# A change to a kernel

A Trainium2 kernel in raw Bass. Each change is traced through the code before it is run; then its result is given, and at the end why.

## The inputs

From the reference program:

~~~python
D_MODEL = 1024
BATCH = 1
SEQ = 256
DEPTH = 2
BLOCK = 128
EPS = 1e-6
NEG = -1e30
MLA_HEADS = 8
MLA_Q_RANK = 256
MLA_KV_RANK = 128
MLA_NOPE = 64
MLA_ROPE = 32
MLA_V = 64
MLA_WIDTH = MLA_HEADS * MLA_V
ROPE_THETA = 10000.0
SWA_HEADS = 8
SWA_KV_HEADS = 2
SWA_GROUP = SWA_HEADS // SWA_KV_HEADS
SWA_HEAD_DIM = 64
SWA_WINDOW = 128
SWA_WIDTH = SWA_HEADS * SWA_HEAD_DIM
SWA_KV_WIDTH = SWA_KV_HEADS * SWA_HEAD_DIM
DIFF_HEADS = 4
DIFF_HEAD_DIM = 64
DIFF_WIDTH = DIFF_HEADS * 2 * DIFF_HEAD_DIM
REL_BUCKETS = 32
REL_MAX_DIST = 128
REL_HEADS = SWA_HEADS + DIFF_HEADS
N_BRANCH = 3
IN_SPLITS = (MLA_Q_RANK, MLA_KV_RANK, MLA_ROPE, MLA_WIDTH,
             SWA_WIDTH, SWA_KV_WIDTH, SWA_KV_WIDTH, SWA_WIDTH,
             DIFF_WIDTH, DIFF_WIDTH, DIFF_WIDTH, DIFF_WIDTH,
             N_BRANCH * D_MODEL)
IN_COLS = sum(IN_SPLITS)
N_EVEN = (DEPTH + 1) // 2
N_ODD = DEPTH // 2
LRU_WIDTH = D_MODEL // 2
LRU_BLOCKS = 8
LRU_BLOCK = LRU_WIDTH // LRU_BLOCKS
TOP_K = 2
def setup_inputs(seed=0):
    out = dict(first_inputs(seed))
    for name, value in second_inputs(seed + 1).items():
        if name != "x":
            out[name + "_2"] = value
    return out
def setup_inputs(seed=0):
    import zlib
    import numpy as np
    out = dict(_drawn_inputs(seed))
    spreads = {}
    factors = {'g_q': 4.65,
     'sink': 8.0,
     'norm_mix_2': 2.936,
     'norm_ffn_2': 2.77,
     'norm_final_2': 8.11,
     'ev_ga_b_2': 8.0,
     'ev_gx_b_2': 8.0,
     'ev_f_b_2': 15.131,
     'od_gate_b_2': 5.156,
     'od_head_norm_2': 4.667}
    for name, (base, spread) in spreads.items():
        noise = np.random.default_rng([zlib.crc32(name.encode()), seed]).standard_normal(out[name].shape)
        drawn = base * np.exp(spread * noise) if base else spread * noise
        out[name] = __import__('jax').numpy.asarray(drawn.astype(out[name].dtype))
    for name, factor in factors.items():
        out[name] = (out[name] * factor).astype(out[name].dtype)
    return out
~~~

## The kernel

This version passes the check below. Parts that the changes do not touch are left out, as marked.

~~~python
from contextlib import ExitStack
import numpy as np
import concourse.bass as bass
from concourse import mybir
F32 = mybir.dt.float32
F32R = mybir.dt.float32r
I32 = mybir.dt.int32
U32 = mybir.dt.uint32
ALU = mybir.AluOpType
ACT = mybir.ActivationFunctionType
AX_X = mybir.AxisListType.X
P = 128
# ... lines 13 to 18 left out
def shape_constants(S):
# ... lines 20 to 47 left out
    before = (j < i)
    flip = np.eye(P)[::-1]
    iota = np.tile(np.arange(P)[None, :], (P, 1))
# ... lines 51 to 56 left out
        self.known, self.counts = known, {}
    def tick(self, sem, *step, by=1):
        self.counts[sem.name] = self.counts.get(sem.name, 0) + by
        self.counts[(sem.name, *step)] = self.counts[sem.name]
        return by
    def when(self, sem, *step):
        return self.known.get((sem.name, *step), 1)
def two_blocks(nc, A, C, out, known):
    _, S, D = A["x"].shape
    L = A["w_in"].shape[0]
    KD, NT = D // P, S // P
    FF = A["ev_ffn_w1_2"].shape[2]
    NE, _, FE = A["od_exp_w1_2"].shape[1:]
    SLOT, RING = 2048, 6
    ticks = Ticks(known)
    tick, when = ticks.tick, ticks.when
    ctx = ExitStack()
    dense = ExitStack()
    def sb(name, *shape, dt=F32, within=ctx):
        t = within.enter_context(nc.sbuf_tensor(name, [P, int(np.prod(shape))], dt))[:, :]
        return split(t, *shape)
# ... lines 78 to 83 left out
    def sem(name):
        return ctx.enter_context(nc.semaphore(name))
# ... lines 86 to 90 left out
    BLK = 512
    EHALF, ERING = KD * BLK // 2, 14
    POOL = EHALF * ERING
    PIECE, PIECES = KD * P, 4
# ... lines 95 to 114 left out
    ident = sb("ident", P)
# ... lines 116 to 119 left out
    with ExitStack() as under:
        sb("below_slots", 2 * NT * P, within=under)
        slots = sb("slots", S, dt=F32R, within=under)
# ... lines 123 to 125 left out
    ring = sb("ring", RING * SLOT, within=dense)
    sq_flat = sb("sq", KD * S, within=dense)
    probs = split(sq_flat, 4, NT, S)
    sq = split(sq_flat, KD, S)
    sbias = sb("sbias", 2 * NT * S, within=dense)
    probsT = sb("probsT", 2, NT, S, within=dense)
    sbias = split(sbias, 2, NT, S)
# ... lines 133 to 140 stand in the diff
    h_tok = sb("h_tok", NT, D)
    acc = h.rearrange("p a b -> p (a b)").rearrange("p (t d) -> p t d", t=NT)
    norm_row = pool[:, 0:D]
    rstd_flat = rstd.rearrange("p a b -> p (a b)")
    pick_tok, gate_tok = split(rstd_flat[:, 0:NT * P], NT, P), split(rstd_flat[:, NT * P:2 * NT * P], NT, P)
    gate_sink = rstd_flat[:, 3 * NT * P:4 * NT * P]
    before, iota = mean[256], mean[128]
    flat = place(3 * KD * S)
    gates = split(flat, 24, S)
# ... lines 150 to 204 left out
    ERING_FIRST = 8
# ... lines 206 to 212 left out
    bank = [ctx.enter_context(nc.psum_tensor(f"bank{i}", [P, 512], F32))[:, :] for i in range(8)]
# ... lines 214 to 226 left out
    def vec(name, i, n=1):
        a = vec_at[name] + i
        return vecs[:, a:a + n]
# ... lines 230 to 242 left out
    fb, eps = few(1), few(1)
    halfb, nsp = few(8), few(4)
    lru_s, lru_p = few(4), few(4)
    MAXI = NE + 3
    assert 2 * S < 4 * (P + 1)
    route = split(few(16 * 8), 16, 8)
    item_pos, item_gate = split(few(NT * (MAXI + 1)), NT, MAXI + 1), split(few(NT * (MAXI + 1)), NT, MAXI + 1)
    item_expert, item_count = few(MAXI + 1), few(1)
    slot_gate = few(1)
    second_id = few(MAXI - NE)
    rtok = few(8)
    ssum = few(2)
# ... lines 255 to 260 left out
    consts_set, rows_ready = sem("consts_set"), sem("rows_ready")
    psum_ready = sem("psum_ready")
    act_step, dve_step, ada_step = sem("act_step"), sem("dve_step"), sem("ada_step")
    weighted_step = sem("weighted_step")
    x_ready, h_ready, sq_ready, rstd_ready = sem("x_ready"), sem("h_ready"), sem("sq_ready"), sem("rstd_ready")
# ... lines 266 to 268 left out
    piece_hi_ready, piece_ready = sem("piece_hi_ready"), sem("piece_ready")
# ... lines 270 to 284 left out
    route_ready, route_act = sem("route_ready"), sem("route_act")
    tok_ready, loaded_norm = sem("tok_ready"), sem("loaded_norm")
    pos_ready = sem("pos_ready")
    item_products, item_scalar, item_vector = sem("item_products"), sem("item_scalar"), sem("item_vector")
    expert_loaded = [sem(f"expert_loaded{i}") for i in range(ERING)]
    last_scalar, last_products, last_vector = sem("last_scalar"), sem("last_products"), sem("last_vector")
    stored = sem("stored")
    stream = []
    where = {}
    loaded_at = []
    def item(key, src, shape=None, copies=None):
        n = len(stream)
        where[key] = n
        shape = shape or tuple(src.shape[1:])
        assert int(np.prod(shape)) <= SLOT
        at = (n % RING) * SLOT
# ... lines 301 to 319 left out
    for l in range(L):
# ... lines 321 to 328 left out
        for key, a, b in edges:
            if key in ("qb", "zb"):
                for i in range(2):
                    src = cols("w_in", l, a, b)
# ... lines 333 to 391 left out
    first = {}
# ... lines 393 to 402 left out
        at = (where[key] % RING) * SLOT
# ... lines 404 to 414 left out
    piece_no = {pc: n for n, pc in enumerate(pieces)}
# ... lines 416 to 422 left out
    written, freed_at = {}, {}
    def wrote(*key):
        tick(psum_ready, *key)
        return 1
    def psum(eng, *key):
        eng.wait_ge(psum_ready, when(psum_ready, *key))
        return bank[known.get(("bank", *key), 0)]
# ... lines 430 to 444 left out
    SCALE = {"a": float(HEAD + ROPE) ** -0.5, "b": HEAD ** -0.5, "c": HEAD ** -0.5, "f": HEAD ** -0.5}
# ... lines 446 to 452 left out
    for blk in range(NBLK + 1):
# ... lines 454 to 457 left out
    NH = len(halves)
    assert NH % 3 == 0 and NH % ERING == 0
    nth = {hf: q for q, hf in enumerate(halves)}
    NORM_AT = NH - ERING_FIRST
    def ring_slot(q):
        n = (q + ERING_FIRST) % ERING
        return expert_ring[:, EHALF * n:EHALF * n + EHALF]
# ... lines 465 to 474 left out
    def span(sem):
        return when(sem, "end") - when(sem, "begin") if known else 0
    def at(sem, i, *step, items=0):
        return i * span(sem) + (when(sem, *step) + items * span(sem))
# ... lines 479 to 481 left out
    def _(pe):
        order = {"gemm": [0, 1, 2, 3], "attn": [4, 5, 6, 7], "acc": [4, 5, 6, 7]}
        turn = {"gemm": 0, "attn": 0}
        busy = {}
        def claim(group, key, freed_by, *step):
            n = order[group][turn[group] % 4]
            turn[group] += 1
            if n in busy:
                pe.wait_ge(busy[n][0], busy[n][1])
            busy[n] = (freed_by, when(freed_by, *step))
            ticks.counts[("bank", *key)] = n
            return bank[n]
# ... lines 494 to 499 left out
        def chunk(key, group, freed_by, step, K, left, right, cols=S, rows=P, base=0, fresh=None):
# ... lines 501 to 507 left out
        def mean_square(key, n, scale, tile=sq, first=0):
# ... lines 509 to 564 left out
                        upper_used[first[tile] + j] = ticks.counts["psum_ready"]
# ... lines 566 to 978 left out
        def chunk_scores(p):
            b = claim("gemm", ("gs", p), gscore_ready, p)
            for n in range(4):
                hd, tok = 2 * p + n // 2, slice(P * (n % 2), P * (n % 2) + P)
# ... lines 983 to 994 left out
        def head_outputs(hd):
            b = claim("attn", ("go", hd), gla_act, "o", hd)
            pe.wait_ge(gscore_ready, when(gscore_ready, hd // 2))
            for t in range(NT):
                for e in range(2):
# ... lines 1000 to 1002 left out
                    for n in range(max(2 * t, 1), 2 * t + 2):
                        pe.wait_ge(gstate_ready, when(gstate_ready, hd // 2, n - 1))
                        tok = slice(S * e + 64 * n, S * e + 64 * n + 64)
# ... lines 1006 to 1040 left out
        router = take("router")
        logits = []
        def token_logits(c):
            if c == 0:
                logits.append(claim("attn", ("logitsT",), route_ready, "logits"))
            pe.wait_ge(weighted_step, when(weighted_step, "odout", c))
# ... lines 1047 to 1049 left out
            if c == KD - 1:
                m.then_inc(psum_ready, wrote("logitsT"))
                release("router")
        for i in range(4):
            w = take("odout", i)
            for j in range(2):
# ... lines 1056 to 1060 left out
                m.then_inc(psum_ready, wrote("odout", 2 * i + j))
                if i + j > 0:
                    mean_square_part(("ffn", 1), 2 * i + j - 1, "attn")
                    token_logits(2 * i + j - 1)
            release("odout", i)
# ... lines 1066 to 1081 stand in the diff
        for t in range(NT):
            m = nc.tensor.matmul(b[:, 8 * t:8 * t + 8], before, route[:, 14 + t], start=True, stop=(t == 0))
            if t == 1:
                m = nc.tensor.matmul(b[:, 8:16], ones_sb, route[:, 14], start=False, stop=True)
# ... lines 1086 to 1094 stand in the diff
        def gather(turned=None):
            for g, n in enumerate((FREE, 2)):
                if turned:
                    pe.wait_ge(turned, when(turned, "h", NT - 1, g))
                for c in range(4):
                    for t in range(NT):
                        m = nc.tensor.matmul(bank[n][:, P * c:P * c + P], h_tok[:, t, P * (4 * g + c):P * (4 * g + c) + P],
                                             pick_tok[:, t], start=(t == 0), stop=(t == NT - 1))
                yield g, m
        def scatter():
            for r, n in enumerate(SC):
                t, half = divmod(r, 2)
                for part in (y_hi, y_lo):
# ... lines 1108 to 1139 stand in the diff
                    m = nc.tensor.transpose(bank[TB][:, P * c:P * c + P], hid[:, P * c:P * c + P], ident)
                m.then_inc(item_products, tick(item_products, "turned", blk))
            def down(blk):
                pe.wait_ge(item_vector, at(item_vector, i, "hT", blk))
                for half in range(2):
                    q = nth[2, blk, half]
                    hi, lo = weights(q, 2)
                    for k in range(2):
                        c = 2 * half + k
                        for n in range(2):
                            col = slice(512 * n, 512 * n + 512)
# ... lines 1151 to 1173 stand in the diff
                if blk > 0:
                    down(blk - 1)
            pe.wait_ge(item_scalar, at(item_scalar, i, "gateT"))
            pe.wait_ge(item_vector, at(item_vector, i, "pick"))
            for g, m in gather():
                m.then_inc(item_products, tick(item_products, "gather", g))
# ... lines 1180 to 1185 stand in the diff
            m.then_inc(last_products, tick(last_products, r))
    @block.scalar
    def _(act):
        def fetch(s, dst, src, **how):
            act.dma_start(dst, src, **how).then_inc(s, tick(s, by=16))
        for dst, ap, n, end in rows:
            base = end - n if dst is rowsA else end - n - NA
            fetch(loaded_rows, dst[base:base + n, :], ap)
        ticks.counts[("loaded_rows", "all")] = ticks.counts["loaded_rows"]
        act.wait_ge(consts_set, when(consts_set, "eps"))
        act.wait_ge(vecs_ready, when(vecs_ready, "all"))
        nc.scalar.activation(c_t, vec("c", 0, 8), ACT.Tanh, scale=0.5).then_inc(act_step, tick(act_step, "c"))
# ... lines 1198 to 1203 left out
        def squares(key, n, src, ready, behind=lambda k: None):
            for k in range(n):
                act.wait_ge(*ready(k))
                nc.scalar.activation(sq[:, k], src[:, k], ACT.Square).then_inc(sq_ready, tick(sq_ready, *key, k))
                behind(k)
# ... lines 1209 to 1216 left out
        def piece_upper(n):
# ... lines 1218 to 1223 left out
            src = piece_source(n)
# ... lines 1225 to 1253 left out
        def root_table():
            nc.scalar.activation(ssum[:, 0:1], eps, ACT.Sqrt, bias=eps)
        def copy_out(key, dst, n=S):
# ... lines 1257 to 1261 left out
        def exps(u):
# ... lines 1263 to 1265 left out
            src = bank[known.get(("bank", "s", br, l, i), 0)] if br == "a" else None
            for t in range(NT):
                s = src[:, S * t:S * t + S] if br == "a" else sbias[:, n % 2, t]
                m = nc.scalar.activation(probs[:, n % 4, t], s, ACT.Exp, bias=nmx[:, n % 4, t:t + 1],
                                         scale=SCALE["a"] if br == "a" else 1.0, accum_out=den[:, n % 4, t:t + 1])
# ... lines 1271 to 1476 left out
        def lru_gate(g, c):
            b = psum(act, "lru", g, c)
            nc.scalar.activation((rg, ig)[g][:, c], b[:, 0:S], ACT.Tanh, scale=0.5,
                                 bias=halfb[:, 4 * g + c:4 * g + c + 1]).then_inc(lru_act, tick(lru_act, "gate", g, c))
# ... lines 1481 to 1511 left out
        nc.scalar.activation(ug, ug, ACT.Sqrt, scale=-1.0).then_inc(lru_act, tick(lru_act, "root"))
# ... lines 1513 to 1548 left out
        EVOUT, UP = piece_no[("evout", 0), 0], piece_no[("f1", 0), 0]
        root_table()
        squares(("ffn", 0), KD, x, lambda k: (x_ready, when(x_ready, "evout", k)),
                behind=lambda k: k < KD - 1 and piece_upper(EVOUT + k + PIECES))
# ... lines 1553 to 1589 left out
        def head_decays(hd):
# ... lines 1591 to 1595 left out
            for n in range(CHUNKS):
                nc.scalar.activation(kstate[:, hd, 64 * n:64 * n + 64], glog[:, hd, 64 * n:64 * n + 64], ACT.Exp,
                                     scale=-1.0, bias=glog[:, hd, 64 * n + 63:64 * n + 64])\
# ... lines 1599 to 1606 left out
        nc.scalar.activation(kintra, kintra, ACT.Exp, scale=-1.0).then_inc(gla_act, tick(gla_act, "exp"))
# ... lines 1608 to 1625 left out
        def head_out(hd):
            b = psum(act, "go", hd)
            m = nc.scalar.activation(sq[:, 2 * hd:2 * hd + 2].rearrange("p a b -> p (a b)"), b, ACT.Square)
            for e in range(2):
                by = tick(sq_ready, "gla", hd, e)
# ... lines 1631 to 1642 left out
        head_out(2)
        head_out(3)
        gate_out(4)
        gate_out(5)
# ... lines 1647 to 1654 stand in the diff
        fetch(loaded_moe, iota, C["iota"])
# ... lines 1656 to 1687 stand in the diff
                        act.wait_ge(item_products, at(item_products, i, "half", nth[3, n, 1]))
                        nc.scalar.activation(hid, bank[2 * (n % 2)], ACT.Silu)\
                            .then_inc(item_scalar, tick(item_scalar, "silu", n))
                    elif step == "hT":
                        act.wait_ge(item_products, at(item_products, i, "turned", n))
                        nc.scalar.activation(hT_hi.rearrange("p a b -> p (a b)"), bank[6], ACT.Copy)\
                            .then_inc(item_scalar, tick(item_scalar, "hT", n))
                    elif step == "gateT":
                        act.wait_ge(item_products, at(item_products, i, "gateT"))
                        nc.scalar.activation(gate_sink, bank[7][:, 0:S], ACT.Copy, accum_out=slot_gate)\
                            .then_inc(item_scalar, tick(item_scalar, "gateT"))
                    elif step == "xe":
# ... lines 1700 to 1708 stand in the diff
                .then_inc(last_scalar, tick(last_scalar, "square", t))
        act.wait_ge(last_scalar, when(last_scalar, "square", NT - 1))
        nc.scalar.activation(ssum, ssum, ACT.Sqrt, scale=1.0 / D, bias=eps).then_inc(last_scalar, tick(last_scalar, "root"))
    @block.vector
    def _(dve):
        V = nc.vector
        def link(m):
            m.then_inc(dve_step, tick(dve_step))
            dve.wait_ge(dve_step, ticks.counts["dve_step"])
        def bank_of(*key):
            return bank[known.get(("bank", *key), 0)]
        V.memset(fb, 0.0).then_inc(consts_set, tick(consts_set, "fb"))
        V.memset(ones_sb, 1.0).then_inc(consts_set, tick(consts_set, "ones"))
        V.memset(eps, EPS).then_inc(consts_set, tick(consts_set, "eps"))
        for n in mean:
            V.memset(mean[n], 1.0 / n).then_inc(consts_set, tick(consts_set, "mean"))
        def modulation_step(l, i, k):
# ... lines 1726 to 1733 left out
            else:
                dve.wait_ge(ada_step, ticks.counts["ada_step"])
# ... lines 1736 to 1805 left out
        def lower(*tiles):
            for tile, j in tiles:
# ... lines 1808 to 1811 left out
                src, dst = upper_source(n)
# ... lines 1813 to 1816 left out
        def stats(u):
# ... lines 1818 to 1820 left out
            src = b.rearrange("p (t k) -> p t k", t=NT)
            if br != "a":
                for t in range(NT):
                    bias = table[:, i if br == "b" else 8 + i // 2, P * (1 - t):P * (1 - t) + S]
# ... lines 1825 to 1827 left out
                src = sbias[:, n % 2]
# ... lines 1829 to 2094 left out
        def residual(*key, weights, behind=lambda c: None):
            for c in range(KD):
                b = psum(dve, *key, c)
                V.tensor_tensor(x[:, c], b[:, 0:S], x[:, c], ALU.add).then_inc(x_ready, tick(x_ready, *key, c))
                behind(c)
                weighted(weights(c), c, *key)
# ... lines 2101 to 2191 left out
        EVOUT, UP = piece_no[("evout", 0), 0], piece_no[("f1", 0), 0]
        residual("evout", weights=lambda c: vec("norm_ffn_2", c),
                 behind=lambda c: c < KD - 1 and piece_lower(EVOUT + c + PIECES))
# ... lines 2195 to 2298 left out
        inverse_tokens("gla", 1, first=4, n=4)
        gated(6)
        head_norm(2)
        head_gate(2)
        head_norm(3)
# ... lines 2304 to 2313 stand in the diff
        for t in range(NT):
            V.tensor_scalar(route[:, t, 0:8], b[:, 8 * t:8 * t + 8], rtok[:, t:t + 1], None, ALU.mult)\
                .then_inc(route_ready, tick(route_ready, "logits"))
        dve.wait_ge(route_ready, when(route_ready, "logits"))
        top, ids, mix = route[:, 2:4], route[:, 6:8], route[:, 8:10]
# ... lines 2319 to 2322 left out
        for t in range(NT):
            m = V.max_index(route[:, 4 + t, 0:8].bitcast(U32), top[:, t], route[:, t, 0:8])
        V.tensor_tensor(mix[:, :, 0:1], top[:, :, 1:2], top[:, :, 0:1], ALU.subtract)\
            .then_inc(route_ready, tick(route_ready, "diff"))
        r = spread_root("ffn", 1)[:, 0:S]
# ... lines 2328 to 2334 stand in the diff
            V.tensor_scalar(one[:, t], iota8, ids[:, t, 0:1], None, ALU.is_equal)
            m = V.tensor_scalar(other[:, t], iota8, ids[:, t, 1:2], None, ALU.is_equal)
        link(m)
        V.tensor_tensor(chosen, one, other, ALU.add).then_inc(route_ready, tick(route_ready, "chosen"))
        dve.wait_ge(route_ready, when(route_ready, "chosen"))
# ... lines 2340 to 2355 left out
        for t in range(NT):
            m = V.tensor_scalar(pick_tok[:, t], iota, item_pos[:, t, 0:1], None, ALU.is_equal)
        m.then_inc(route_ready, tick(route_ready, "picked"))
        second, rank, part = route[:, 0], route[:, 1], route[:, 5:11].rearrange("p (j t) e -> p j t e", t=NT)
        mine, number = route[:, 2:5], route[:, 11:14]
        V.tensor_scalar(second, b[:, 16:24], float(P), None, ALU.is_gt)\
            .then_inc(pos_ready, tick(pos_ready, "all"))
        dve.wait_ge(pos_ready, when(pos_ready, "all"))
# ... lines 2364 to 2369 stand in the diff
            m = V.scalar_tensor_tensor(mine[:, j], rank, float(j), second, ALU.is_equal, ALU.mult)
        link(m)
        each = [P, MAXI - NE, NE]
        for t in range(NT):
            m = V.scalar_tensor_tensor(part[:, :, t], item_pos[:, t, 0:NE].unsqueeze(1).broadcast_to(each), float(-P),
# ... lines 2375 to 2379 left out
        for t in range(NT):
            m = V.tensor_tensor(part[:, :, t], item_gate[:, t, 0:NE].unsqueeze(1).broadcast_to(each), mine, ALU.mult)
        link(m)
        for t in range(NT):
            m = V.tensor_reduce(item_gate[:, t, NE:MAXI], part[:, :, t], AX_X, ALU.add)
        link(m)
        link(V.tensor_tensor(number, iota8.unsqueeze(1).broadcast_to(each), mine, ALU.mult))
        link(V.tensor_reduce(second_id, number, AX_X, ALU.add))
# ... lines 2388 to 2405 stand in the diff
            V.tensor_tensor(a, bank[(2, 3, 6, 7)[r]], a, ALU.add).then_inc(sem, tick(sem, "add", r))
        def lower_results(sem, wait):
            for n in range(2):
                dve.wait_ge(*wait(n))
                half = slice(512 * n, 512 * n + 512)
# ... lines 2411 to 2430 stand in the diff
                                        hT_hi.rearrange("p a b -> p (a b)").bitcast(F32), ALU.subtract)\
                            .then_inc(item_vector, tick(item_vector, "hT", n))
                    elif step == "y":
                        lower_results(item_vector, lambda n: (item_scalar, at(item_scalar, i, "y", n)))
                    elif step == "gateT":
# ... lines 2436 to 2447 stand in the diff
                        m = V.tensor_tensor(xe_lo[:, 4 * n:4 * n + 4].rearrange("p a b -> p (a b)"), bank[GB[n]],
                                            xe_hi[:, 4 * n:4 * n + 4].rearrange("p a b -> p (a b)").bitcast(F32),
# ... lines 2450 to 2455 stand in the diff
            dve.wait_ge(last_products, when(last_products, r))
            add(r, last_vector)
        dve.wait_ge(last_scalar, when(last_scalar, "root"))
        V.reciprocal(ssum, ssum).then_inc(last_vector, tick(last_vector, "rstd"))
# ... lines 2460 to 2480 left out
        freed_at[n] = (flog_spread, ticks.counts["flog_spread"])
# ... lines 2482 to 2485 left out
        for step in range(3):
# ... lines 2487 to 2502 left out
    def _(sp):
        sp.dma_start(ident, C["ident"]).then_inc(ident_in, tick(ident_in, "all", by=16))
        sp.dma_start(xin, A["x"][0].rearrange("(t p) d -> p t d", p=P)).then_inc(x_in, tick(x_in, "x", by=16))
        w13 = {w: A[f"od_exp_w{w}_2"].rearrange("l e (a k p) f -> (l e) a p k f", a=2, p=P) for w in (1, 3)}
        w2 = A["od_exp_w2_2"].rearrange("l e (a k p) n -> (l e) a p k n", k=2, p=P)
        def load(e, q):
            w, blk, half = halves[q]
            dst = ring_slot(q)
            if w == 2:
                src, dst = w2[e, 2 * blk + half], split(dst, 2, D)
            else:
                src, dst = w13[w][e, half][:, :, BLK * blk:BLK * blk + BLK], split(dst, 4, BLK)
            sp.dma_start(dst, src).then_inc(expert_loaded[q % ERING], 16)
        for n, (_, copies) in enumerate(stream):
            if n >= RING:
                sp.wait_ge(*freed_at[n - RING])
            for tile, src in copies:
                sp.dma_start(tile, src).then_inc(slot_loaded[n % RING], 16)
        sp.wait_ge(psum_ready, when(psum_ready, "gg", KD - 1))
        for q in range(ERING - 2):
            load(0, q)
        sp.wait_ge(psum_ready, when(psum_ready, "odout", KD - 1))
        for q in range(ERING - 2, ERING):
            load(0, q)
        sp.wait_ge(route_ready, when(route_ready, "items"))
        count = sp.value_load(item_count[0:1, 0:1].bitcast(I32), min_val=NE, max_val=MAXI)
        def expert(i):
            return sp.value_load(item_expert[0:1, bass.ds(i, 1)].bitcast(I32), min_val=0, max_val=NE - 1)
# ... lines 2531 to 2546 stand in the diff
            sp.dma_start(out[0, P * t:P * t + P, :], acc[:, t]).then_inc(stored, tick(stored, by=16))
        sp.wait_ge(stored, ticks.counts["stored"])
    ctx.close()
    return ticks.counts
# ... lines 2551 to 2556 left out
def kernel(**inputs):
# ... lines 2558 to 2562 left out
    for _ in range(3):
        nc = bacc.Bacc("TRN2", target_bir_lowering=False, num_devices=1)
        A = {n: nc.dram_tensor(f"in_{n}", a.shape, mybir.dt.from_np(a.dtype), kind="ExternalInput").ap()
# ... lines 2566 to 2572 left out
~~~

## The check

Each version is built for the chip and then run in the instruction-level simulator with its race detector on. The run must end, and the outputs must be finite and agree with the reference within bounds. A version can fail by a data race, a semaphore race, a deadlock, NaN or inf, wrong values, a read of memory that it has not written, or a refusal by the build. The simulator fills memory that was never written with NaN and refuses most reads of bytes that still belong to an earlier tile. The race detector takes semaphore waits and drains, with what follows from them, as order. Queue order serves between TensorE's matmuls and transposes, except in the row-tile case below; on another engine it does not order a compute instruction's write after an earlier compute instruction's read, whatever the distance. It also counts as data races, when nothing orders them, two engines on one PSUM bank and 32-partition quadrant, reads included; two matmuls from different row tiles of one tiling mode into one bank and quadrant; and two Pool instructions in which different Q7 cores both read or both write the same 16 partitions, the cores being counted from each operand's start partition. A wait on an engine's compute instruction covers its earlier compute instructions. Most reads of SBUF or PSUM bytes last written under another tensor's name are refused, padding included.

## Change 1, to the kernel above

~~~diff
--- before.py
+++ after.py
@@ -133,8 +133,9 @@
     tmp = sb("tmp", 2, S, within=dense)
     h_upper2 = sb("h_upper2", KD // 2, S, dt=F32R, within=dense)
     dense.close()
-    w_hi = [sb(f"w_hi{i}", EHALF, dt=F32R) for i in range(3)]
-    w_lo = [sb(f"w_lo{i}", EHALF, dt=F32R) for i in range(3)]
+    w_hi, w_lo = [None] * 3, [None] * 3
+    for i in (1, 2, 0):
+        w_hi[i], w_lo[i] = sb(f"w_hi{i}", EHALF, dt=F32R), sb(f"w_lo{i}", EHALF, dt=F32R)
     xe_hi, xe_lo = sb("xe_hi", KD, P, dt=F32R), sb("xe_lo", KD, P, dt=F32R)
     hT_hi, hT_lo = sb("hT_hi", 4, P, dt=F32R), sb("hT_lo", 4, P, dt=F32R)
     hid = sb("hid", BLK)
@@ -1066,16 +1067,13 @@
         mean_square_part(("ffn", 1), KD - 1, "attn")
         token_logits(KD - 1)
         spread(("ffn", 1), 0, NT, h_ready, "ffn", 1, KD - 1)
-        def turn_rows(name, src, t, g):
-            b = claim("attn", (name + "tok", t, g), tok_ready, name, t, g)
-            for c in range(4):
-                if name == "h":
-                    pe.wait_ge(h_ready, when(h_ready, "ffn", 1, 4 * g + c))
-                m = nc.tensor.transpose(b[:, P * c:P * c + P], src[:, 4 * g + c, P * t:P * t + P], ident)
-            m.then_inc(psum_ready, wrote(name + "tok", t, g))
         for g in range(2):
+            pe.wait_ge(h_ready, when(h_ready, "ffn", 1, 4 * g + 3))
             for t in range(NT):
-                turn_rows("h", h, t, g)
+                b = claim("attn", ("htok", t, g), tok_ready, "h", t, g)
+                for c in range(4):
+                    m = nc.tensor.transpose(b[:, P * c:P * c + P], h[:, 4 * g + c, P * t:P * t + P], ident)
+                m.then_inc(psum_ready, wrote("htok", t, g))
         pe.wait_ge(loaded_moe, when(loaded_moe, "all"))
         pe.wait_ge(route_ready, when(route_ready, "chosen"))
         b = claim("gemm", ("pos",), pos_ready, "all")
@@ -1086,9 +1084,10 @@
         for t in range(NT):
             m = nc.tensor.matmul(b[:, 16:24], ones_sb, route[:, 14 + t], start=(t == 0), stop=(t == 1))
         m.then_inc(psum_ready, wrote("pos"))
-        for g in range(2):
-            for t in range(NT):
-                turn_rows("x", x, t, g)
+        def wait_banks(*banks):
+            for n in banks:
+                if n in busy:
+                    pe.wait_ge(*busy.pop(n))
         UP = [(0, 1), (2, 3)]
         Y, TB, FREE = (4, 5), 6, 7
         SC = (2, 3, 6, 7)
@@ -1108,32 +1107,37 @@
                     m = nc.tensor.matmul(bank[n], slots[:, P * t:P * t + P], part[:, 512 * half:512 * half + 512],
                                          start=part is y_hi, stop=part is y_lo)
                 yield r, m
-        pe.wait_ge(consts_set, when(consts_set, "hid"))
-        for n in Y:
-            pe.wait_ge(*busy[n])
-            m = nc.tensor.matmul(bank[n], hid[:, 0:P], hid, start=True, stop=True)
-        m.then_inc(item_products, tick(item_products, by=max(span(item_products), 1)))
-        ticks.counts[("item_products", "begin")] = ticks.counts["item_products"]
-        for n in range(8):
-            if n in busy:
-                pe.wait_ge(*busy[n])
+        wait_banks(FREE, 2)
         pe.wait_ge(route_ready, when(route_ready, "picked"))
         for g, m in gather(tok_ready):
             m.then_inc(psum_ready, wrote("gather", g))
-        pe.wait_ge(route_ready, when(route_ready, "items"))
-        count = pe.value_load(item_count[0:1, 0:1].bitcast(I32), min_val=NE, max_val=MAXI)
-        with pe.Fori(0, count) as i:
+        wait_banks(3, 4, 5, 6)
+        for n, (g, t) in zip((3, 4, 5, 6), ((0, 0), (0, 1), (1, 0), (1, 1))):
+            for c in range(4):
+                m = nc.tensor.transpose(bank[n][:, P * c:P * c + P], x[:, 4 * g + c, P * t:P * t + P], ident)
+                if n == 3 and c == 0:
+                    m.then_inc(item_products, tick(item_products, by=max(span(item_products), 1)))
+            m.then_inc(psum_ready, wrote("xtok", t, g))
+            ticks.counts[("bank", "xtok", t, g)] = n
+        wait_banks(0, 1)
+        def expert_item(i, first=False):
+            owed = [0]
+            def count_product(m, *step):
+                m.then_inc(item_products, tick(item_products, *step) + owed.pop())
+                owed.append(0)
             def weights(q, a):
                 pe.wait_ge(item_vector, at(item_vector, i, "lo", q))
                 return [split(w[q % 3], a, EHALF // a) for w in (w_hi, w_lo)]
             def up(blk, w, b):
                 for half in range(2):
                     q = nth[w, blk, half]
+                    if first and q < 2:
+                        pe.wait_ge(route_ready, when(route_ready, "xe_lo", half))
                     hi, lo = weights(q, 4)
                     for k in range(4):
                         c = 4 * half + k
                         m = product(b, (xe_hi[:, c], xe_lo[:, c]), (hi[:, k], lo[:, k]), c == 0, c == KD - 1)
-                    m.then_inc(item_products, tick(item_products, "half", q))
+                    count_product(m, "half", q)
             def turn_hidden(blk):
                 pe.wait_ge(item_vector, at(item_vector, i, "hid", blk))
                 for c in range(4):
@@ -1151,23 +1155,33 @@
                             m = product(bank[Y[n]], (hT_hi[:, c], hT_lo[:, c]), (hi[:, k, col], lo[:, k, col]),
                                         blk == 0 and c == 0, blk == NBLK - 1 and c == 3)
                     m.then_inc(item_products, tick(item_products, "half", q))
-            pe.wait_ge(item_vector, at(item_vector, i, "xe", items=-1))
+            if not first:
+                pe.wait_ge(item_vector, at(item_vector, i, "xe", items=-1))
             for blk in range(NBLK):
                 b1, b3 = UP[blk % 2]
-                if blk == 1:
+                if blk == 1 and first:
+                    for g in range(2):
+                        for t in range(NT):
+                            pe.wait_ge(tok_ready, when(tok_ready, "x", t, g))
+                if blk == 1 and not first:
                     pe.wait_ge(item_vector, at(item_vector, i, "add", 0))
                 up(blk, 1, bank[b1])
-                if blk == 1:
+                if blk == 1 and not first:
                     pe.wait_ge(item_vector, at(item_vector, i, "add", 2))
                 if blk > 0:
                     turn_hidden(blk - 1)
                 up(blk, 3, bank[b3])
-                if blk == 0:
+                if blk == 0 and first:
+                    owed[0] = sum(tick(item_products, "scatter", r) for r in range(4))
+                elif blk == 0:
                     pe.wait_ge(item_vector, at(item_vector, i, "y"))
                     for r, m in scatter():
                         m.then_inc(item_products, tick(item_products, "scatter", r))
                 if blk == 1:
-                    pe.wait_ge(item_vector, at(item_vector, i, "add", 3))
+                    if first:
+                        pe.wait_ge(route_ready, when(route_ready, "gates"))
+                    else:
+                        pe.wait_ge(item_vector, at(item_vector, i, "add", 3))
                     for t in range(NT):
                         m = nc.tensor.transpose(bank[FREE][:, P * t:P * t + P], gate_tok[:, t], ident)
                     m.then_inc(item_products, tick(item_products, "gateT"))
@@ -1180,6 +1194,12 @@
                 if g == 0:
                     turn_hidden(NBLK - 1)
             down(NBLK - 1)
+        expert_item(-1, first=True)
+        pe.wait_ge(route_ready, when(route_ready, "items"))
+        count = pe.value_load(item_count[0:1, 0:1].bitcast(I32), min_val=NE, max_val=MAXI)
+        ticks.counts[("item_products", "begin")] = ticks.counts["item_products"]
+        with pe.Fori(0, count - 1) as i:
+            expert_item(i)
         ticks.counts[("item_products", "end")] = ticks.counts["item_products"]
         pe.wait_ge(last_vector, when(last_vector, "y"))
         for r, m in scatter():
@@ -1647,8 +1667,20 @@
         token_root("gla", 1, first=4, n=4)
         gate_out(6)
         gate_out(7)
-        root_table()
-        squares(("ffn", 1), KD, x, lambda k: (x_ready, when(x_ready, "odout", k)))
+        nc.scalar.activation(ssum[:, 0:1], eps, ACT.Sqrt, bias=eps)\
+            .then_inc(item_scalar, tick(item_scalar, by=max(span(item_scalar), 1)))
+        def piece_of_expert(i, q, *freed, more=0):
+            act.wait_ge(expert_loaded[q % ERING], i * (16 * NH // ERING) + 16 * (NH // ERING + q // ERING + 1))
+            for s, value in freed:
+                act.wait_ge(s, value)
+            nc.scalar.activation(w_hi[q % 3], ring_slot(q), ACT.Copy)\
+                .then_inc(item_scalar, tick(item_scalar, "hi", q) + more)
+        def first_pieces(k):
+            if k == 3:
+                piece_of_expert(-1, 0, (piece_ready, when(piece_ready, piece_no[("gg3",), 1])), freed_at[where["odout", 0]])
+            if k == 5:
+                piece_of_expert(-1, 1, freed_at[where["odout", 2]])
+        squares(("ffn", 1), KD, x, lambda k: (x_ready, when(x_ready, "odout", k)), behind=first_pieces)
         token_root("ffn", 1)
         act.wait_ge(psum_ready, when(psum_ready, "ms", "ffn", 1))
         fetch(loaded_moe, before, C["before"])
@@ -1656,32 +1688,37 @@
         ticks.counts[("loaded_moe", "all")] = ticks.counts["loaded_moe"]
         act.wait_ge(route_ready, when(route_ready, "diff"))
         nc.scalar.activation(route[:, 8:10, 1:2], route[:, 8:10, 0:1], ACT.Exp).then_inc(route_act, tick(route_act, "exp"))
-        for name, dst in (("h", h_tok), ("x", acc)):
-            for g in range(2):
-                for t in range(NT):
-                    b = psum(act, name + "tok", t, g)
-                    nc.scalar.activation(dst[:, t, 512 * g:512 * g + 512], b, ACT.Copy)\
-                        .then_inc(tok_ready, tick(tok_ready, name, t, g))
+        def token_copy(name, dst, t, g):
+            b = psum(act, name + "tok", t, g)
+            nc.scalar.activation(dst[:, t, 512 * g:512 * g + 512], b, ACT.Copy).then_inc(tok_ready, tick(tok_ready, name, t, g))
         GB = (7, 2)
-        nc.scalar.activation(slot_gate, eps, ACT.Copy, scale=0.0)\
-            .then_inc(item_scalar, tick(item_scalar, by=max(span(item_scalar), 1)))
-        ticks.counts[("item_scalar", "begin")] = ticks.counts["item_scalar"]
-        act.wait_ge(route_ready, when(route_ready, "items"))
-        count = act.value_load(item_count[0:1, 0:1].bitcast(I32), min_val=NE, max_val=MAXI)
+        for g in range(2):
+            for t in range(NT):
+                token_copy("h", h_tok, t, g)
+        for g in range(2):
+            psum(act, "gather", g)
+            nc.scalar.activation(xe_hi[:, 4 * g:4 * g + 4].rearrange("p a b -> p (a b)"), bank[GB[g]], ACT.Copy)\
+                .then_inc(tok_ready, tick(tok_ready, "xe_hi", g))
+        for g in range(2):
+            for t in range(NT):
+                token_copy("x", acc, t, g)
         def copy_results(sem, wait, *step):
             act.wait_ge(*wait)
             for n in range(2):
                 nc.scalar.activation(y_hi[:, 512 * n:512 * n + 512], bank[4 + n], ACT.Copy, scale=slot_gate)\
                     .then_inc(sem, tick(sem, *step, n))
-        with act.Fori(0, count) as i:
+        def expert_item(i, first=False):
             for q, (w, blk, half) in enumerate(halves):
-                act.wait_ge(expert_loaded[q % ERING], i * (16 * NH // ERING) + 16 * (q // ERING + 1))
-                act.wait_ge(item_products, at(item_products, i, "half", q - 3) if q >= 3 else
-                            at(item_products, i, "half", q - 3 + NH, items=-1))
-                nc.scalar.activation(w_hi[q % 3], ring_slot(q), ACT.Copy)\
-                    .then_inc(item_scalar, tick(item_scalar, "hi", q))
+                if first and q == 2:
+                    piece_of_expert(i, q, freed_at[where["router",]], more=2)
+                elif q > 2 or not first:
+                    piece_of_expert(i, q, (item_products, at(item_products, i, "half", q - 3) if q >= 3 else
+                                           at(item_products, i, "half", q - 3 + NH, items=-1)))
                 for step, n in after(q):
-                    if step == "y":
+                    if step == "y" and first:
+                        for half in range(2):
+                            tick(item_scalar, "y", half)
+                    elif step == "y":
                         act.wait_ge(item_scalar, at(item_scalar, i, "gateT", items=-1))
                         copy_results(item_scalar, (item_products, at(item_products, i, "half", NH - 1, items=-1)), "y")
                     elif step == "hid":
@@ -1700,9 +1737,15 @@
                         act.wait_ge(item_products, at(item_products, i, "gather", n))
                         nc.scalar.activation(xe_hi[:, 4 * n:4 * n + 4].rearrange("p a b -> p (a b)"), bank[GB[n]],
                                              ACT.Copy).then_inc(item_scalar, tick(item_scalar, "xe", n))
+        expert_item(-1, first=True)
+        act.wait_ge(route_ready, when(route_ready, "items"))
+        count = act.value_load(item_count[0:1, 0:1].bitcast(I32), min_val=NE, max_val=MAXI)
+        ticks.counts[("item_scalar", "begin")] = ticks.counts["item_scalar"]
+        with act.Fori(0, count - 1) as i:
+            expert_item(i)
         ticks.counts[("item_scalar", "end")] = ticks.counts["item_scalar"]
-        act.wait_ge(item_scalar, at(item_scalar, count, "gateT", items=-1))
-        copy_results(last_scalar, (item_products, at(item_products, count, "half", NH - 1, items=-1)), "y")
+        act.wait_ge(item_scalar, at(item_scalar, count, "gateT", items=-2))
+        copy_results(last_scalar, (item_products, at(item_products, count, "half", NH - 1, items=-2)), "y")
         for t in range(NT):
             act.wait_ge(last_vector, when(last_vector, "add", 2 * t + 1))
             nc.scalar.activation(h_tok[:, t], acc[:, t], ACT.Square, accum_out=ssum[:, t:t + 1])\
@@ -2304,10 +2347,15 @@
         gated(7)
         head_gate(3)
         V.memset(item_gate[:, :, NE:], 0.0)
-        V.memset(item_pos[:, :, NE:], -1.0)
+        V.memset(item_pos[:, :, NE:], -1.0).then_inc(item_vector, tick(item_vector, by=max(span(item_vector), 1)))
         V.tensor_copy(item_expert[:, 0:NE].bitcast(I32), iota8)
         V.memset(item_expert[:, NE:].bitcast(I32), 0).then_inc(route_ready, tick(route_ready, "cleared"))
-        residual("odout", weights=lambda c: vec("norm_ffn_2", 8 + c))
+        def expert_lower(i, q, more=0):
+            dve.wait_ge(item_scalar, at(item_scalar, i, "hi", q))
+            V.tensor_tensor(w_lo[q % 3], ring_slot(q), w_hi[q % 3].bitcast(F32), ALU.subtract)\
+                .then_inc(item_vector, tick(item_vector, "lo", q) + more)
+        residual("odout", weights=lambda c: vec("norm_ffn_2", 8 + c),
+                 behind=lambda c: c in (4, 6) and expert_lower(-1, c // 2 - 2))
         inverse_tokens("ffn", 1)
         b = psum(dve, "logitsT")
         dve.wait_ge(rstd_ready, when(rstd_ready, "ffn", 1))
@@ -2328,7 +2376,6 @@
         dve.wait_ge(weighted_step, ticks.counts["weighted_step"])
         for c in range(0, KD, 2):
             V.tensor_tensor(h[:, c:c + 2], h[:, c:c + 2], twice(r), ALU.mult).then_inc(h_ready, two(h_ready, "ffn", 1, c))
-        V.memset(hid, 0.0).then_inc(consts_set, tick(consts_set, "hid"))
         dve.wait_ge(route_ready, when(route_ready, "diff"))
         link(V.tensor_copy(ids[:, :, 0:2], route[:, 4:6, 0:2].bitcast(U32)))
         for t in range(NT):
@@ -2364,6 +2411,12 @@
         link(V.tensor_tensor_scan(rank, ones_sb[:, 0:8], second, 0.0, ALU.mult, ALU.add))
         link(V.tensor_scalar(part[:, 0, 0, 0:1], rank[:, 7:8], float(NE), None, ALU.add))
         V.tensor_copy(item_count.bitcast(I32), part[:, 0, 0, 0:1]).then_inc(route_ready, tick(route_ready, "items"))
+        GB = (7, 2)
+        for g in range(2):
+            dve.wait_ge(tok_ready, when(tok_ready, "xe_hi", g))
+            V.tensor_tensor(xe_lo[:, 4 * g:4 * g + 4].rearrange("p a b -> p (a b)"), bank[GB[g]],
+                            xe_hi[:, 4 * g:4 * g + 4].rearrange("p a b -> p (a b)").bitcast(F32), ALU.subtract)\
+                .then_inc(route_ready, tick(route_ready, "xe_lo", g))
         dve.wait_ge(route_ready, when(route_ready, "items"))
         link(V.tensor_tensor(rank, rank, second, ALU.subtract))
         for j in range(MAXI - NE):
@@ -2388,18 +2441,7 @@
         link(V.tensor_copy(item_expert[:, NE:MAXI].bitcast(I32), second_id))
         for t in range(NT):
             m = V.tensor_scalar(gate_tok[:, t], iota, item_pos[:, t, 0:1], item_gate[:, t, 0:1], ALU.is_equal, ALU.mult)
-        link(m)
-        link(V.tensor_scalar(slots, gate_tok.rearrange("p a b -> p (a b)"), 2.0, None, ALU.is_gt))
-        GB = (7, 2)
-        for g in range(2):
-            part_hi, part_lo = (t[:, 4 * g:4 * g + 4].rearrange("p a b -> p (a b)") for t in (xe_hi, xe_lo))
-            psum(dve, "gather", g)
-            link(V.tensor_copy(part_hi, bank[GB[g]]))
-            m = V.tensor_tensor(part_lo, bank[GB[g]], part_hi.bitcast(F32), ALU.subtract)
-        m.then_inc(item_vector, tick(item_vector, by=max(span(item_vector), 1)))
-        ticks.counts[("item_vector", "begin")] = ticks.counts["item_vector"]
-        dve.wait_ge(tok_ready, when(tok_ready, "x", NT - 1, 1))
-        count = dve.value_load(item_count[0:1, 0:1].bitcast(I32), min_val=NE, max_val=MAXI)
+        m.then_inc(route_ready, tick(route_ready, "gates"))
         def add(r, sem):
             t, half = divmod(r, 2)
             a = acc[:, t, 512 * half:512 * half + 512]
@@ -2411,20 +2453,25 @@
                 m = V.scalar_tensor_tensor(y_lo[:, half], bank[4 + n], slot_gate, y_hi[:, half].bitcast(F32), ALU.mult,
                                            ALU.subtract)
             m.then_inc(sem, tick(sem, "y"))
-        with dve.Fori(0, count) as i:
+        def expert_item(i, first=False):
             for q, (w, blk, half) in enumerate(halves):
-                dve.wait_ge(item_scalar, at(item_scalar, i, "hi", q))
-                V.tensor_tensor(w_lo[q % 3], ring_slot(q),
-                                w_hi[q % 3].bitcast(F32), ALU.subtract).then_inc(item_vector, tick(item_vector, "lo", q))
+                if q > 1 or not first:
+                    expert_lower(i, q, more=int(first and q == 2))
+                owed = 0
                 for step, n in after(q):
-                    if step == "add":
+                    if step == "add" and first:
+                        owed = sum(tick(item_vector, "add", r) for r in range(4))
+                    elif step == "y" and first:
+                        tick(item_vector, "y")
+                    elif step == "add":
                         for r in range(4):
                             dve.wait_ge(item_products, at(item_products, i, "scatter", r))
                             add(r, item_vector)
                     elif step == "hid":
                         dve.wait_ge(item_scalar, at(item_scalar, i, "silu", n))
                         V.tensor_tensor(hid, hid, bank[2 * (n % 2) + 1], ALU.mult)\
-                            .then_inc(item_vector, tick(item_vector, "hid", n))
+                            .then_inc(item_vector, tick(item_vector, "hid", n) + owed)
+                        owed = 0
                     elif step == "hT":
                         dve.wait_ge(item_scalar, at(item_scalar, i, "hT", n))
                         V.tensor_tensor(hT_lo.rearrange("p a b -> p (a b)"), bank[6],
@@ -2436,12 +2483,13 @@
                         dve.wait_ge(item_scalar, at(item_scalar, i, "gateT"))
                         V.tensor_scalar(slots, gate_sink, 0.0, None, ALU.is_gt)                            .then_inc(item_vector, tick(item_vector, "slots"))
                     elif step == "pick":
+                        upcoming = slice(1, 2) if first else bass.ds(i + 2, 1)
                         for t in range(NT):
-                            V.tensor_scalar(pick_tok[:, t], iota, item_pos[:, t, bass.ds(i + 1, 1)], None, ALU.is_equal)
+                            V.tensor_scalar(pick_tok[:, t], iota, item_pos[:, t, upcoming], None, ALU.is_equal)
                         dve.wait_ge(item_products, at(item_products, i, "gateT"))
                         for t in range(NT):
-                            m = V.tensor_scalar(gate_tok[:, t], iota, item_pos[:, t, bass.ds(i + 1, 1)],
-                                                item_gate[:, t, bass.ds(i + 1, 1)], ALU.is_equal, ALU.mult)
+                            m = V.tensor_scalar(gate_tok[:, t], iota, item_pos[:, t, upcoming],
+                                                item_gate[:, t, upcoming], ALU.is_equal, ALU.mult)
                         m.then_inc(item_vector, tick(item_vector, "pick"))
                     elif step == "xe":
                         dve.wait_ge(item_scalar, at(item_scalar, i, "xe", n))
@@ -2450,6 +2498,12 @@
                                             ALU.subtract)
                         if n == 1:
                             m.then_inc(item_vector, tick(item_vector, "xe"))
+        expert_item(-1, first=True)
+        dve.wait_ge(tok_ready, when(tok_ready, "x", NT - 1, 1))
+        count = dve.value_load(item_count[0:1, 0:1].bitcast(I32), min_val=NE, max_val=MAXI)
+        ticks.counts[("item_vector", "begin")] = ticks.counts["item_vector"]
+        with dve.Fori(0, count - 1) as i:
+            expert_item(i)
         ticks.counts[("item_vector", "end")] = ticks.counts["item_vector"]
         lower_results(last_vector, lambda n: (last_scalar, when(last_scalar, "y", n)))
         for r in range(4):
@@ -2531,16 +2585,16 @@
         with sp.Fori(0, count - 1) as i:
             e, following = expert(i), expert(i + 1)
             for q in range(NH):
-                sp.wait_ge(item_vector, at(item_vector, i, "lo", q))
+                sp.wait_ge(item_vector, at(item_vector, i, "lo", q, items=-1))
                 if q + ERING < NH:
                     load(e, q + ERING)
                 else:
                     load(following, q + ERING - NH)
         e = expert(count - 1)
         for q in range(NH - ERING):
-            sp.wait_ge(item_vector, at(item_vector, count, "lo", q, items=-1))
+            sp.wait_ge(item_vector, at(item_vector, count, "lo", q, items=-2))
             load(e, q + ERING)
-        sp.wait_ge(item_vector, at(item_vector, count, "lo", NORM_AT, items=-1))
+        sp.wait_ge(item_vector, at(item_vector, count, "lo", NORM_AT, items=-2))
         sp.dma_start(norm_row, A["norm_final_2"].partition_broadcast(P)).then_inc(loaded_norm, tick(loaded_norm, by=16))
         for t in range(NT):
             sp.wait_ge(last_vector, when(last_vector, "out", t))
~~~

### Trace

1. Hunks in order.
- Allocation: the six `w_hi/w_lo` tiles (EHALF = 8·512/2 = 2048 floats each) are created in order 1, 2, 0.
- PE: `turn_rows` is inlined for h; `wait_banks` is added; the `hid` warm-up matmuls go. The x transposes move after the gather into banks 3 to 6, and the first carries the `item_products` bump. The body becomes `expert_item`, run once with i=-1, then `Fori(0, count - 1)`.
- ACT: the `item_scalar` bump moves to the Sqrt; pieces 0 and 1 are copied inside `squares`; `xe_hi` is made on ACT; the first item is peeled.
- DVE: the `item_vector` bump moves to a memset; `expert_lower` runs at c=4 and c=6; `xe_lo` moves up; the initial `slots` and the `hid` memset go; the first item is peeled and `pick` indices shift.
- SP and tails: `items=` is lowered by one.

2. Do early `w` writes hit live ring data? `ring` is 6·2048 floats, and the `w` tiles fill the same total from the closed `dense` region. If both start at one address, w[1] is ring slots 0 and 1, w[2] is 2 and 3, w[0] is 4 and 5. The item order of the stream is left out. A stream ending gg3, odout 0..3, router, with gg3 in slot 4, matches every wait:
- w[0] waits for `piece_ready` of gg3 and for odout 0.
- w[1] (odout 1 and 2) waits for `freed_at[where["odout", 2]]`.
- w[2] (odout 3 and router) waits for `freed_at[where["router",]]`.

The lo writes follow through `item_scalar`. Under a different order, odout 3 in slot 1 would be hit at c=6, but then the gg3 wait would serve nothing. The printed lines do not settle the order and show no overlap.

3. Do the interleaved early pieces deadlock? Piece 0 follows square 3 and needs expert load 0, which SP issues after `gg`. DVE at c=4 waits for hi 0, which needs only x_ready 3 and earlier work. Piece 1 follows square 5 and needs odout 2 released, that is product 5, which PE issues after the mean-square part of 3 and `token_logits(3)`. Those need sq 3 (done) and weighted 3, issued before `expert_lower(-1, 0)`. DVE at c=6 then waits for hi 1. There is no cycle.

4. Loads: 6·NBLK halves divisible by 14 gives for example NH=42. At i=-1, q=0: -48+16·(3+0+1)=16, the first load. At i=0: 64, the fourth load of that slot. This is right for item 1.

5. Bumps: let V be the `item_vector` span. The bump gives V, the first lo 0 makes V+1, `begin` is 2V, and the loop's lo 0 is 2V+1. Keys hold the later loop trace, so `at(-1, "lo", 0)` = -V+2V+1 = V+1. This closes provided the peeled item ticks like a loop trip. Three build passes suffice: the second pass has the true span, the third has its counts.

6. Do the skipped steps keep offsets? PE skips four scatters after up(0,3); the next `count_product` is half (1,1,0), adding 1+4, the loop's value there. ACT skips two `y` ticks, and hi 2 carries `more=2`. DVE skips one `y`, and lo 2 carries 1. The four adds ride on `hid`. Since lo 0 and lo 1 come first, `after(0)` must hold no tick, `y` must sit beside q=1 or 2, and `add` must share a trip with `hid`. The body of `after` is left out. The amounts 2, 1 and 4 equal the skipped ticks, so the totals agree, and no printed line contradicts the places.

7. Can an increment reach the wrong wait? After its bump each item semaphore is incremented by one engine; the bumps are on those same engines. The bump alone gives span, below the first-item values. The extra amounts are added at instructions whose own targets include them. No semaphore race appears.

8. PSUM. Gather uses banks 7 and 2 after `wait_banks(FREE, 2)`. If `pos` is in bank 2, PE waits for `pos_ready`, which DVE reaches after "picked" without needing the gather. ACT copies bank 7 then 2; DVE subtracts each after `tok_ready "xe_hi"`. x transposes go to 3..6 after the h copies or earlier owners are waited for. `busy.pop` removes only waits already made. Block 0 writes banks 0 and 1 after `wait_banks(0, 1)`. Block 1 writes 2 and 3: bank 2 is freed by the `xe_lo` 1 wait, bank 3 by the four "x" waits. Bank 6 and the Y banks 4, 5 follow those; bank 7 follows `xe_lo` 0. No two engines meet in one bank, which the Trainium skill's PSUM page calls a collision even for reads.

9. SBUF reuse. `xe_hi/xe_lo` follow the six tiles and so overlay `sq`. ACT waited on `psum_ready "ms"` before them; DVE follows ACT. `acc` aliases `h`: ACT's x copies wait for x transposes issued after all h transposes on PE. The wait on h_ready 4g+3 covers the lower columns on DVE.

10. Does removal leave unwritten reads?
- `hid`: the warm-up reads went with the memset; Silu writes it before the multiply.
- `slot_gate`: gateT's `accum_out` writes it before the loop's first `copy_results`.
- `slots`: the first item's gateT step writes it and ticks "slots"; scatter runs in loop trip 0 after "y".
- `y_hi/y_lo`: the first scatter follows their first write.

11. Data hazards on DVE. The link after `gate_tok` is gone, but its next reader is PE, behind "gates". The peeled `pick` rewrites `pick_tok` before waiting on gateT: is gather still reading? DVE earlier waited for `xe_hi` 0 and 1, which follow both gathers. `gate_tok` is rewritten after gateT. `w_lo[0]` for q=3 follows hi 3, which follows half 0.

12. Indices. Peeled pick takes column 1; trip i handles item i+1 and picks i+2. The last trip i=count-2 picks column count, at most MAXI, inside width MAXI+1. ACT's tail with `items=-2` gives trip count-2, the last item. SP waits i with `items=-1`: i=0 is the peeled item. Its tail -2 also matches.

13. Does "items" close a cycle? DVE issues it before its peeled item; PE and ACT wait after theirs. SP reads count in time to load halves 14 and on. DVE's wait for `xe_hi` depends on "picked", issued earlier, and PE's block 1 wait for x depends on ACT copies issued before ACT's peeled item. It closes.

14. Operands are legal: ACT and DVE read PSUM and write SBUF; each subtract has at most one PSUM input. Total allocation is unchanged.

15. The forecast is a pass. The riskiest access is the early write of `w_hi[0]` and `w_hi[1]` into ring bytes, closed by `freed_at[where["odout", 2]]` and the gg3 and odout 0 waits under the matching stream order; next is the tick placement in the unseen `after`.

Verdict before the run: it passes the check (chance of passing: 80 in 100).

### Result

The version passed the check. It also gave the right result on a Trainium2 chip.

## Why change 1 passed

A near version read memory that it had not written, or went out of bounds:

~~~text
RuntimeError: Attempt to read data for sbuf tensor xe_hi (id: 46) accessed memory that's potentially conflicting with
  - sq (line 76, 
~~~

From that version to this one (the hunks that bear on the fault; 5 others are left out):

~~~diff
--- before.py
+++ after.py
@@ -1131,5 +1133,5 @@
                     q = nth[w, blk, half]
                     if first and q < 2:
-                        pe.wait_ge(tok_ready, when(tok_ready, "xe_lo", half))
+                        pe.wait_ge(route_ready, when(route_ready, "xe_lo", half))
                     hi, lo = weights(q, 4)
                     for k in range(4):
@@ -2414,5 +2417,5 @@
             V.tensor_tensor(xe_lo[:, 4 * g:4 * g + 4].rearrange("p a b -> p (a b)"), bank[GB[g]],
                             xe_hi[:, 4 * g:4 * g + 4].rearrange("p a b -> p (a b)").bitcast(F32), ALU.subtract)\
-                .then_inc(tok_ready, tick(tok_ready, "xe_lo", g))
+                .then_inc(route_ready, tick(route_ready, "xe_lo", g))
         dve.wait_ge(route_ready, when(route_ready, "items"))
         link(V.tensor_tensor(rank, rank, second, ALU.subtract))
~~~

The change makes DVE read `xe_hi` after ACT has written it into bytes last held under `sq`, and that is where it could most easily have broken. ACT copies half 0, then half 1. For each `g`, DVE waits on `when(tok_ready, "xe_hi", g)`, subtracts and signals.

In this version DVE signals `tick(route_ready, "xe_lo", g)`, so every printed increment of `tok_ready` comes from ACT, in its own order: four h copies, two `xe_hi` copies, four x copies. Count 6 therefore means that both `xe_hi` halves are written.

The near version signalled `tick(tok_ready, "xe_lo", g)` instead. Four h copies, `xe_hi` 0 and DVE's own `xe_lo` 0 also make 6, which is the value that stands for `xe_hi` 1. DVE could then read the second half of `xe_hi` while those bytes still belonged to `sq`. The message names exactly those two tensors. It does not name the instruction, so the second subtract is the likely reader.

The deciding rule comes from the code's counting: a wait compares only a total, so another engine's increment can stand in for the awaited one. The refusal of bytes last written under another name is the check's own rule. PE's wait moved to `route_ready` with the signal.

The trace in hindsight. Step 8 touched the deciding line: "DVE subtracts each after `tok_ready "xe_hi"`". It took that wait as sound without counting who increments `tok_ready`. Step 7 looked for mixed increments only on the item semaphores, so the 4+1+1=6 case was never ruled out. Step 9 did find that `xe_hi` overlays `sq`. Step 15 put the main risk in the early `w_hi` writes, which is not where the near version broke. Steps 2 and 6 rested on left-out lines, the stream order and `after`. The result settles both for the simulator run: no overlap with live ring data was refused, and the skipped ticks agree. The recount of step 4, -48+64=16, stands for its example NH of 42.

To carry over. When a copy moves to another engine and the two hand data back and forth, list every engine that increments the awaited semaphore, and check that the consumer's own signal cannot supply the count it waits for next.
